# A change to a kernel

A Trainium2 kernel in raw Bass. Each change is traced through the code before it is run; then its result is given, and at the end why.

## The inputs

From the reference program:

~~~python
D_MODEL = 1024
BATCH = 1
SEQ = 512
DEPTH = 1
CHUNK = 64
N_META = 16
N_PAD = CHUNK - N_META
EPS = 1e-6
SSD_EXPAND = 2
SSD_D_INNER = SSD_EXPAND * D_MODEL
SSD_HEAD_DIM = 64
SSD_N_HEADS = SSD_D_INNER // SSD_HEAD_DIM
SSD_N_GROUPS = 8
SSD_HEADS_PER_GROUP = SSD_N_HEADS // SSD_N_GROUPS
SSD_D_STATE = 128
SSD_CONV_W = 4
SSD_CONV_DIM = SSD_D_INNER + 2 * SSD_N_GROUPS * SSD_D_STATE
SC_WIDTH = D_MODEL
SC_CONV_W = 3
N_BRANCH = 2
PEER_HEADS = 8
PEER_N_KEYS = 128
PEER_N_EXPERTS = PEER_N_KEYS * PEER_N_KEYS
PEER_D_KEY = 256
PEER_HALF = PEER_D_KEY // 2
PEER_TOPK = 16
PEER_BLOCK = CHUNK
PROJ_SIZES = (
    SSD_D_INNER,
    SSD_D_INNER,
    SSD_N_GROUPS * SSD_D_STATE,
    SSD_N_GROUPS * SSD_D_STATE,
    SSD_N_HEADS,
    SC_WIDTH,
    SC_WIDTH,
    SC_WIDTH,
    N_BRANCH * D_MODEL,
)
PROJ_TOTAL = sum(PROJ_SIZES)
N_HEADS_A = 8
N_KV_A = 2
HEAD_DIM_A = 64
WINDOW = 128
BLOCK = 128
N_HEADS_B = 8
QK_NOPE = 64
QK_ROPE = 32
V_DIM_B = 64
Q_LORA = 256
def setup_inputs(seed=0):
    out = dict(first_inputs(seed))
    for name, value in second_inputs(seed + 1).items():
        if name != "x":
            out[name + "_2"] = value
    return out
def setup_inputs(seed=0):
    import zlib
    import numpy as np
    out = dict(_drawn_inputs(seed))
    spreads = {}
    factors = {'ssd_conv_b': 3.0,
     'ssd_d': 3.41,
     'q_a_norm_2': 8.0,
     'kv_a_norm_2': 5.047,
     'post_norm_mix_2': 10.119,
     'pre_norm_mlp_2': 36.752,
     'post_norm_mlp_2': 52.94,
     'sinks_2': 7.207}
    for name, (base, spread) in spreads.items():
        noise = np.random.default_rng([zlib.crc32(name.encode()), seed]).standard_normal(out[name].shape)
        drawn = base * np.exp(spread * noise) if base else spread * noise
        out[name] = __import__('jax').numpy.asarray(drawn.astype(out[name].dtype))
    for name, factor in factors.items():
        out[name] = (out[name] * factor).astype(out[name].dtype)
    return out
~~~

## The kernel

This version passes the check below. Parts that the changes do not touch are left out, as marked.

~~~python
from collections import namedtuple
from contextlib import ExitStack
import concourse.bass as bass
import numpy as np
from concourse import mybir
F32 = mybir.dt.float32
BF16 = mybir.dt.bfloat16
I32 = mybir.dt.int32
U32 = mybir.dt.uint32
ALU = mybir.AluOpType
ACT = mybir.ActivationFunctionType
AX = mybir.AxisListType.X
ds = bass.ds
P = 128
D = 1024
KD = D // P
S = 512
NT = S // P
TT = 2
TOK = TT * P
META = 16
# ... lines 22 to 28 stand in the diff
HEADS, HDIM, GROUPS, STATE = 32, 64, 8, 128
HPG = HEADS // GROUPS
GW = HPG * HDIM
# ... lines 32 to 40 left out
PH, NKEY, TOPK = 8, 128, 16
SLOTS = PH * TOPK
HA, KVA, DA = 8, 2, 64
# ... lines 44 to 50 left out
class Chain:
    def __init__(self, eng, sem):
        self.eng, self.sem, self.n = eng, sem, 0
# ... lines 54 to 58 left out
    def link(self, ins):
        self.mark(ins)
        self.wait()
# ... lines 62 to 65 left out
def _program(nc, t, out, top):
# ... lines 67 to 72 left out
    def sem(name, keep=False):
# ... lines 74 to 93 left out
    def sbuf(ctx, name, shape, dt=F32):
        return ctx.enter_context(nc.sbuf_tensor(unique(name), shape, dt))
    def psum(ctx, name, shape, dt=F32):
        return ctx.enter_context(nc.psum_tensor(unique(name), shape, dt))
# ... lines 98 to 105 left out
    ident = sbuf(top, "ident", [P, P])
# ... lines 107 to 112 left out
    with nc.Block() as block:
        @block.gpsimd
        def _(pool):
            pool.memset(ident[:], 0.0).then_inc(const_init, 1)
# ... lines 117 to 139 left out
    block = top.enter_context(nc.Block())
# ... lines 141 to 143 left out
    def norm_turn(tag, src, gain, dst, off, load=None, meta=None, row_gain_dram=None, keep=None, turn=True,
                  bg=None, ahead=(), constants=(), ready=None):
        n_tiles = src.shape[1]
        with ExitStack() as ctx:
# ... lines 148 to 153 left out
            scale = sbuf(ctx, tag + "scale", [P, n_tiles + 1])
# ... lines 155 to 212 left out
            def _(dve):
                enter(dve)
                chain = Chain(dve, step)
                for n, (x, y, i, rows) in enumerate(parts):
# ... lines 217 to 224 left out
                    else:
                        dve.tensor_scalar(y, x, scale[0:rows, i:i + 1], None, ALU.mult).then_inc(scaled, 1)
# ... lines 227 to 292 left out
    h = sbuf(top, "h", [P, NT, D])
    part_h = [h[:, i * TT:(i + 1) * TT, :] for i in range(2)]
# ... lines 295 to 301 stand in the diff
        uT = sbuf(first, "uT", [P, KD, L])
# ... lines 303 to 313 left out
        state = sbuf(first, "state", [P, INNER])
# ... lines 315 to 319 left out
        def block_one(half, buffers, lend, bg, plans):
            M = 0 if half else META
# ... lines 322 to 325 left out
            with ExitStack() as ctx:
                z = sbuf(ctx, "z", [P, TT, INNER])
                with ExitStack() as mixed:
                    xs = sbuf(mixed, "xs", [P, TT, INNER])
                    cf = sbuf(mixed, "cf", [P, GROUPS, M + TOK])
                    dt = sbuf(mixed, "dt", [P, TT + 1, HEADS])
# ... lines 332 to 338 stand in the diff
                            conv, carry, buffers, half, bg, (small_in, 16 * SMALL_LOADS))
                    end_stage()
                    plan()
                    scan(frame, (ident, identb, upper, ones, hidden, eps),
                         z, xs, xs_meta, bt, bt_meta, bf, cf, dt, state, small.head_rows, half, bg)
                    end_stage()
                with ExitStack() as mixed:
                    yT = sbuf(mixed, "yT", [P, INNER // P, TOK])
                    plan()
                    merge(frame, ident, uT, z, yT, tiles_of(z[:]), tiles_of(u1[:]), part_h[half], small, half, bg)
# ... lines 349 to 355 stand in the diff
                end_stage()
                plan()
                route(frame, slab_loader, ident, xT, slab, chosen[half], weight[half],
                      state, small.count, bg, [f[2] for f in first], chosen_ready)
                end_stage()
        free = h[:].rearrange("p m d -> p (m d)")
# ... lines 362 to 368 stand in the diff
        block_one(1, [uT[:, i, 0:META + TOK - SC_TAPS + 1] for i in range(7)],
                  (part_h[1], tiles_of(u1[:])), bg, PLAN_ONE + (UNITS,))
# ... lines 371 to 374 left out
    def block_two(half, seen, now, plans):
# ... lines 376 to 384 left out
        with ExitStack() as ctx:
# ... lines 386 to 389 left out
            with ExitStack() as heads:
                qaT = sbuf(heads, "qaT", [P, WA // P, TOK])
                with ExitStack() as part:
                    xT = sbuf(part, "xT", [P, KD, TOK])
                    slab = [sbuf(part, f"in2_slab{i}", [P, KD, SLAB]) for i in range(2)]
# ... lines 395 to 417 left out
        with ExitStack() as ctx:
            y = sbuf(ctx, "mlp_y", [P, TT, D])
            xT = sbuf(ctx, "mlp_xT", [P, KD, TOK])
            slab = [sbuf(ctx, f"mlp_slab{i}", [P, KD, SLAB]) for i in range(2)]
# ... lines 422 to 436 left out
def project(frame, slab_loader, ident, uT, z, xs, xs_meta, bt, bt_meta, bf, cf, dt, constants, carry,
            buffers, half, bg, constants_in):
    nc, t, sem, sbuf, psum, block, enter, leave, leave_sync = frame
    M = 0 if half else META
    W = M + TOK
    A = META + TOK if half else 0
    CONV = 4 * KD
    w_in = t["w_in"][0]
    with ExitStack() as ctx:
        slab = [sbuf(ctx, f"in_slab{i}", [P, KD, SLAB]) for i in range(2)]
# ... lines 447 to 450 left out
        bank = [psum(ctx, f"product{i}", [P, 512]) for i in range(4)]
# ... lines 452 to 457 left out
        product, pre_ready = sem("product_done"), sem("conv_in_ready")
# ... lines 459 to 466 left out
        def _(sp):
            enter(sp)
            for s in range(2):
                sp.dma_start(slab[s][:], w3[:, :, O_XS + s * SLAB:O_XS + (s + 1) * SLAB]).then_inc(landed[s], 16)
# ... lines 471 to 475 left out
        def _(pe):
# ... lines 477 to 500 left out
            for m in range(TT + (M > 0)):
                rows = P if m < TT else META
                at = A + M + m * P if m < TT else 0
# ... lines 504 to 508 left out
            for s in range(INNER // SLAB):
                pe.wait_ge(landed[s % 2], 16 * (CONV // 8 + s // 2 + 1))
                for m in range(TT):
# ... lines 512 to 514 left out
                    at = A + M + m * P
# ... lines 516 to 523 left out
        def _(act):
# ... lines 525 to 534 left out
            def drain(n):
# ... lines 536 to 540 left out
                act.activation(dst[:, :, c:c + P], turned[n % 2][:, 0:TT, :], ACT.Copy).then_inc(turn_used, 1)
            for n in range(CONV + 3):
                if n < CONV:
# ... lines 544 to 551 left out
                    act.activation(pre[n % 2][:, CONV_TAPS - 1:], bank[n % 4][:, 0:W], ACT.Copy).then_inc(pre_ready, 1)
# ... lines 553 to 559 left out
            for n in range(INNER // SLAB * TT):
                s, m = n // TT, n % TT
                act.wait_ge(product, CONV + 2 * (n + 1))
                act.activation(z[:, m, s * SLAB:(s + 1) * SLAB], bank[n % 4][:], ACT.Silu).then_inc(z_used, 1)
# ... lines 564 to 567 left out
        def _(dve):
# ... lines 569 to 571 left out
                for b in pre:
                    dve.memset(b[:, 0:CONV_TAPS - 1], 0.0).then_inc(cleared, 1)
# ... lines 574 to 580 stand in the diff
                    ins = dve.scalar_tensor_tensor(a, b[:, k:k + W], taps[:, n, k:k + 1], a, ALU.mult, ALU.add)
                    if k < CONV_TAPS - 1:
# ... lines 583 to 592 left out
def scan(frame, consts, z, xs, xs_meta, bt, bt_meta, bf, cf, dt, state, rows, half, bg):
    nc, t, sem, sbuf, psum, block, enter, leave, leave_sync = frame
    ident, identb, upper, ones, hidden, eps = consts
    M = 0 if half else META
    C = TT + (M > 0)
    N = GROUPS * TT
    SETS = 1 + (M > 0)
    QUAD = 4
    QW = QUAD * GW
    FIRST = GROUPS if M else 0
    with ExitStack() as ctx:
# ... lines 604 to 613 left out
        xend = sbuf(ctx, "xend", [P, 2, QW])
        decay = [sbuf(ctx, f"decay{i}", [P, HPG, P]) for i in range(2)]
        mixer = [sbuf(ctx, f"mixer{i}", [P, HPG, P]) for i in range(2)]
        y = sbuf(ctx, "y", [P, GW])
        square = sbuf(ctx, "y_square", [P, GW])
# ... lines 619 to 629 stand in the diff
            sem(x) for x in ("dt_ready", "adt_ready", "sums_done", "left_ready", "exps_ready"))
        staged, seg_done, decay_done, mixer_ready, off_done, yo_done, state_done, y_ready = (
            sem(x) for x in ("staged", "seg_done", "decay_done", "mixer_ready", "off_done", "yo_done",
                             "state_done", "y_ready"))
# ... lines 634 to 647 left out
        def _(act):
            enter(act)
            for n, (x, y_) in enumerate(each(soft[1], soft[2])):
                act.wait_ge(abs_ready, n + 1)
                act.activation(y_, x, ACT.Exp, scale=-1.0).then_inc(exp_ready, 1)
# ... lines 653 to 670 left out
            for q in range(N + 2):
                if q < N:
                    c, g = q // GROUPS, q % GROUPS
                    act.wait_ge(seg_done, q + 1)
                    if q >= 2:
                        act.wait_ge(mixer_ready, q - 1)
                    for h in range(HPG):
                        ins = act.activation(decay[q % 2][:, h, :], seg[q % 2][:, h, :], ACT.Exp,
                                             bias=nacum[:, c, g * HPG + h:g * HPG + h + 1])
# ... lines 680 to 687 stand in the diff
        @block.vector
        def _(dve):
# ... lines 690 to 722 left out
            if M:
                dve.tensor_copy(totals[0:META, TT], v[0:META, TT]).then_inc(totals_ready, 1)
# ... lines 725 to 729 left out
            if M:
                x = heads(xs_meta[:, :], HDIM)
                chain.link(dve.tensor_tensor(x, x, per_head(soft[0][0:META, TT, :], HDIM), ALU.mult))
                dve.tensor_tensor(x, x, per_head(to_end[0:META, TT, :], HDIM), ALU.mult).then_inc(meta_ready, 1)
            def stage(quad):
# ... lines 735 to 738 left out
                d, e = heads(xdt[:, quad % 2, :], HDIM), heads(xend[:, quad % 2, :], HDIM)
                chain.link(dve.tensor_tensor(d, x, per_head(soft[0][:, c, h], HDIM), ALU.mult))
                chain.mark(dve.tensor_tensor(e, d, per_head(to_end[:, c, h], HDIM), ALU.mult))
                dve.tensor_tensor(x, x, per_head(rows[:, 2, h], HDIM), ALU.mult).then_inc(staged, 1)
# ... lines 743 to 749 stand in the diff
                dve.wait_ge(yo_done, q + 1)
                if q:
# ... lines 752 to 759 left out
            for q in range(N + 1):
                if q < N:
                    c, g = q // GROUPS, q % GROUPS
                    h, w = slice(g * HPG, (g + 1) * HPG), slice(g * GW, (g + 1) * GW)
                    dve.wait_ge(decay_done, q + 1)
# ... lines 765 to 783 stand in the diff
                dve.tensor_tensor(heads(z[:, c, :], GW), heads(z[:, c, :], GW),
                                  per_head(scale[:, c * GROUPS:(c + 1) * GROUPS], GW), ALU.mult)
# ... lines 786 to 789 left out
        def _(pe):
# ... lines 791 to 798 left out
            def begin(q):
                c, g = q // GROUPS, q % GROUPS
# ... lines 801 to 808 stand in the diff
                    a = adt[:, c, g * HPG + h:g * HPG + h + 1].to_broadcast([P, P])
                    ins = pe.matmul(seg[q % 2][:, h, :], a, upper[:], start=False, stop=h == HPG - 1,
                                    skip_group_check=True)
                ins.then_inc(seg_done, 1)
# ... lines 813 to 815 left out
                pe.wait_ge(meta_ready, 1)
# ... lines 817 to 823 stand in the diff
            def inside(q):
                pe.wait_ge(mixer_ready, q + 1)
                for h in range(HPG):
                    ins = pe.matmul(yo[q % 2][:, 0, h * HDIM:(h + 1) * HDIM], mixer[q % 2][:, h, :],
# ... lines 828 to 855 stand in the diff
        self.landed = [sem(f"rows_landed{i}", keep=True) for i in range(self.RING)]
# ... lines 857 to 865 stand in the diff
        return half, section % 2 == 0, section // 2, at
    def by_tensor(self, n):
        return sum(1 for x in self.tensor_units if x < n)
    def by_vector(self, n):
        return n - self.by_tensor(n)
    def row(self, n):
        return self.rows[:, n % self.RING, :]
    def start(self, half, u, h, chosen, weight, ready):
# ... lines 874 to 876 left out
        def _(pool):
            for n in range(half * UNITS, (half + 1) * UNITS):
                _, dot, m, at = self.place(n)
# ... lines 880 to 882 left out
                if before in self.tensor_units:
                    pool.wait_ge(self.pe_used, self.by_tensor(before + 1))
                elif before >= 0:
                    pool.wait_ge(self.rows_used, self.by_vector(before + 1))
                pool.indirect_dma_start(
                    out=self.row(n), out_offset=None, in_=self.tables[0 if dot else 1],
# ... lines 889 to 918 stand in the diff
            dots = half * UNITS + (2 * m + 1) * SLOTS
            if dots > self.goal:
                break
            act.wait_ge(self.rows_used, self.by_vector(dots))
            act.activation(self.coef[:, m, :], self.coef[:, m, :], ACT.Gelu).then_inc(self.gelu_ready, 1)
            self.active += 1
    def use(self, dve, n):
        for n in range(self.done, min(self.done + n, self.goal)):
            half, dot, m, at = self.place(n)
            u, h, weight = self.halves[half]
            if dot:
                self._dot(dve, n, u[:, m, :], self.coef[:, m, at:at + 1])
            else:
                if at == 0:
                    dve.wait_ge(self.gelu_ready, half * TT + m + 1)
                    dve.tensor_tensor(self.coef[:, m, :], self.coef[:, m, :], weight[:, m, :],
                                      ALU.mult).then_inc(self.coef_ready, 1)
                    dve.wait_ge(self.coef_ready, half * TT + m + 1)
                if n not in self.tensor_units:
                    turn = self.by_vector(n) - self.by_vector(n - at)
                    self._add(dve, n, turn, (u if turn % 2 else h)[:, m, :], self.coef[:, m, at:at + 1])
                if at == SLOTS - 1:
                    self._sum_up(dve, n + 1, u[:, m, :], h[:, m, :])
            self.done = n + 1
# ... lines 943 to 946 left out
    def _add(self, dve, n, turn, o, coef):
        dve.wait_ge(self.landed[n % self.RING], 16 * (n // self.RING + 1))
        dve.wait_ge(self.rows_used, self.by_vector(n) - 1)
        if turn == 1:
            dve.tensor_scalar(o, self.row(n), coef, None, ALU.mult).then_inc(self.rows_used, 1)
        else:
            dve.scalar_tensor_tensor(o, self.row(n), coef, o, ALU.mult, ALU.add).then_inc(self.rows_used, 1)
    def _sum_up(self, dve, end, u, h):
        shared = self.by_tensor(end) > self.by_tensor(end - SLOTS)
        dve.wait_ge(self.rows_used, self.by_vector(end))
# ... lines 957 to 963 stand in the diff
                ins = dve.tensor_tensor(o, o, self.total[side][:], ALU.add)
        ins.then_inc(self.complete, 1)
    def use_rest(self, dve):
        self.use(dve, self.goal - self.done)
def merge(frame, ident, uT, z, yT, gates, vT, h, small, half, bg):
    nc, t, sem, sbuf, psum, block, enter, leave, leave_sync = frame
# ... lines 970 to 975 left out
    with ExitStack() as ctx:
        slab = [sbuf(ctx, f"mix_slab{i}", [P, KD, SLAB]) for i in range(2)]
# ... lines 978 to 985 left out
        product = sem("mix_product_done")
# ... lines 987 to 1020 left out
        def _(pe):
# ... lines 1022 to 1040 left out
            def tiles(r, lhs, rhs, k_tiles, w, twice=False):
                if r >= 2:
                    wait_drained(pe, r - 2)
                for j in range(2):
                    for k in range(k_tiles):
                        ins = pe.matmul(pair[r % 2][:, j, 0:w], lhs(j, k), rhs(k), start=k == 0, stop=k == k_tiles - 1)
# ... lines 1047 to 1052 stand in the diff
                for q in range(2):
                    conv = (n - CONV) % 3 < 2
                    tiles(r, lambda j, k: slab[n % 2][:, k, (2 * q + j) * P:(2 * q + j + 1) * P],
# ... lines 1056 to 1080 left out
        def _(act):
            enter(act)
            act.sem_inc(gates_used, 4)
            for j in range(KI):
                act.wait_ge(turned_done, j + 1)
                act.activation(yT[:, j, :], turned[j % 4][:, 0, :], ACT.Copy,
                               scale=gain[:, j:j + 1]).then_inc(turned_used, 1)
# ... lines 1088 to 1092 left out
            for s in range(2):
                for q in range(2):
# ... lines 1095 to 1097 left out
                    act.activation(sc[:, 2 * q:2 * q + 2, :], pair[q % 2][:, :, 0:W], ACT.Copy).then_inc(sc_used, 1)
# ... lines 1099 to 1102 left out
        def _(dve):
# ... lines 1104 to 1152 left out
            for n in range(OUT, OUT + 2):
                for m in range(TT):
# ... lines 1155 to 1157 left out
                    if bg:
                        bg.use(dve, BG_MERGE[5])
# ... lines 1160 to 1166 stand in the diff
    w_q = t["peer_w_q"][0].rearrange("(k p) n -> p k n", p=P)
    Q = 2 * PH
    with ExitStack() as ctx:
# ... lines 1170 to 1173 left out
        rest = sbuf(ctx, "score_rest", [P, TT, NKEY])
        best_now = sbuf(ctx, "best_now", [P, TT, TOPK])
# ... lines 1176 to 1181 stand in the diff
        pairs = sbuf(ctx, "pairs", [P, PH, TOPK * TOPK])
        pairs_rest = sbuf(ctx, "pairs_rest", [P, PH, TOPK * TOPK])
# ... lines 1184 to 1198 stand in the diff
            enter(sp)
            sp.dma_start(keys[:], t["peer_sub_keys"][0].rearrange("h j k d -> k (h j) d")).then_inc(keys_in, 16)
            slab_loader(sp, slab, landed, scores_done, 4,
# ... lines 1202 to 1204 left out
        def _(pe):
# ... lines 1206 to 1222 left out
            for i in range(0, 2):
                for j in range(8):
# ... lines 1225 to 1228 left out
                    for k in range(KD):
                        ins = pe.matmul(product[j % 2][:, 0:TOK], slab[j // 4][:, k, c:c + P], uT[:, k, :],
                                        start=k == 0, stop=k == KD - 1)
# ... lines 1232 to 1240 stand in the diff
            enter(act)
            for b in range(Q // 4):
                act.wait_ge(turned_done, b + 1)
                act.activation(keysT[:, 4 * b:4 * b + 4, :], turned[b % 2][:], ACT.Copy).then_inc(turned_used, 1)
            act.sem_inc(q_used, 2)
            act.sem_inc(scores_used, 2)
            def drain_scores(i, j):
                act.wait_ge(scores_done, i * 8 + (j + 1))
                act.wait_ge(searched, i * 8 + (j + 1))
                act.activation(score[j % 2][:], scores[j % 2][:, 0:TT, :], ACT.Copy).then_inc(scores_used, 1)
            for i in range(0, 2):
                for j in range(8):
                    act.wait_ge(product_done, i * 8 + (j + 1))
                    act.wait_ge(scores_used, i * 8 + (j + 1))
# ... lines 1255 to 1268 stand in the diff
            enter(dve)
# ... lines 1270 to 1299 left out
            for m in range(TT):
                row = lambda x: x[:, ds(m, 1), :].rearrange("p a (h j n) -> p (a h) j n", j=2, n=TOPK)
# ... lines 1302 to 1310 left out
                dve.tensor_tensor(top_[:], top_[:], expsum[:].unsqueeze(2).to_broadcast([P, PH, TOPK]),
                                  ALU.subtract).then_inc(centred, 1)
                p = pos[:].rearrange("p h k -> p (h k)")
# ... lines 1314 to 1320 stand in the diff
                        hit, half_posf[:, half, :].unsqueeze(2).to_broadcast([P, SLOTS, TOPK]),
                        count[:].unsqueeze(1).to_broadcast([P, SLOTS, TOPK]), ALU.is_equal))
# ... lines 1323 to 1329 left out
                dve.scalar_tensor_tensor(
                    chosen[:, ds(m, 1), :].rearrange("p a n -> p (a n)"), key_no[:, 0, :], float(NKEY),
                    key_no[:, 1, :], ALU.mult, ALU.add).then_inc(chosen_ready, 1)
# ... lines 1333 to 1335 left out
                chain.link(dve.tensor_tensor(
                    weight[:, ds(m, 1), :].rearrange("p a (h k) -> p (a h) k", k=TOPK), top_[:],
                    expsum[:].unsqueeze(2).to_broadcast([P, PH, TOPK]), ALU.mult))
# ... lines 1339 to 1345 stand in the diff
LATENT = DA * KVA + Q_LORA + KV_LORA + ROPE
O2_QA = 2 * D
O2_KA = O2_QA + WA
O2_END = O2_KA + KVA * DA + LATENT
def project_two(frame, slab_loader, xT, slab, landed, gates, qaT, kaT, latent, twice, bg):
    nc, t, sem, sbuf, psum, block, enter, leave, leave_sync = frame
    w_in = t["w_in_2"][0].rearrange("(k p) n -> p k n", p=P)
    REST = O2_END - O2_KA
    with ExitStack() as ctx:
        rest = sbuf(ctx, "in2_rest", [P, KD, REST])
        twice_ready = sem("ka_twice_ready")
        bank = [psum(ctx, f"in2_product{i}", [P, 2, TOK]) for i in range(4)]
        narrow = psum(ctx, "kr_product", [P, TT, ROPE])
        rest_in, product, drained, narrow_done = (
            sem(x) for x in ("in2_rest_in", "in2_product_done", "in2_drained", "kr_done"))
        GATES, QA, KA = 8, 10, 11
        @block.sync
        def _(sp):
# ... lines 1364 to 1368 left out
            sp.dma_start(slab[0][:], w_in[:, :, O2_QA:O2_QA + SLAB]).then_inc(landed[0], 16)
# ... lines 1370 to 1408 left out
        def _(act):
            enter(act)
            act.sem_inc(drained, 4)
            for i in range(0, 2):
# ... lines 1413 to 1415 left out
                if i == 0:
                    act.wait_ge(rest_in, 16)
                    for j in range(KVA):
                        act.activation(twice[:, :, j, :].rearrange("p k (a d) -> p k a d", a=2),
                                       rest[:, :, j * DA:(j + 1) * DA].unsqueeze(2).to_broadcast([P, KD, 2, DA]),
                                       ACT.Copy).then_inc(twice_ready, 1)
            n = GATES
            for dst in [qaT[:, 0:2, :], qaT[:, 2:4, :], kaT[:]]:
                act.wait_ge(product, n + 1)
                act.activation(dst, bank[n % 4][:], ACT.Copy).then_inc(drained, 1)
# ... lines 1426 to 1442 left out
def latent_heads(frame, ident, eps, small, constants_in, latent, qbT, kbT, values, half, bg):
    nc, t, sem, sbuf, psum, block, enter, leave, leave_sync = frame
# ... lines 1445 to 1452 left out
    with ExitStack() as ctx:
# ... lines 1454 to 1459 left out
        scale = sbuf(ctx, "latent_scale", [P, TT, 2])
# ... lines 1461 to 1470 left out
        bank = [psum(ctx, f"lat_bank{i}", [P, 512]) for i in range(4)]
# ... lines 1472 to 1475 left out
        product, q_ready, kv_ready, step = (sem(x) for x in ("lat_product", "q_tm_ready", "kv_tm_ready", "rope_step"))
# ... lines 1477 to 1486 left out
        def _(act):
# ... lines 1488 to 1495 left out
            act.activation(root[:, :, 0], ss[:, :, 0], ACT.Sqrt, scale=1.0 / Q_LORA, bias=eps[:]).then_inc(rooted, 1)
            act.activation(root[:, :, 1], ss[:, :, 1], ACT.Sqrt, scale=1.0 / KV_LORA, bias=eps[:]).then_inc(rooted, 1)
            act.wait_ge(*constants_in)
            for j in range(3):
                act.wait_ge(turned_done, j + 1)
                act.activation(latT[:, j, :], lturn[j][:, 0:TT, :].rearrange("p m c -> p (m c)"), ACT.Copy,
                               scale=gain[:, j:j + 1]).then_inc(latT_ready, 1)
            act.wait_ge(reduced, 1)
            act.activation(wave[:], wave[:], ACT.Sin).then_inc(waved, 1)
            for m in range(TT):
                for side in range(2):
                    act.wait_ge(product, 4 * m + 2 + side + 1)
                    b = bank[2 + side][:].rearrange("p (h d) -> p h d", d=KVB)
                    act.activation(k_tm[:, m, 4 * side:4 * side + 4, 0:NOPE], b[:, :, 0:NOPE], ACT.Copy)
                    act.activation(values[:, m, 4 * side:4 * side + 4, :], b[:, :, NOPE:], ACT.Copy).then_inc(kv_ready, 1)
            for n in range(0, 2 * HB, 2):
                act.wait_ge(head_turned, n + 1)
                act.activation(qbT[0:QB, n // 2, :], bank[n % 4][0:QB, 0:TOK], ACT.Copy).then_inc(head_used[0], 1)
# ... lines 1514 to 1517 left out
        def _(dve):
# ... lines 1519 to 1522 left out
            for m in range(TT):
                dve.tensor_scalar(normed[:, m, 0:2, :], latent[:, m, CQ:CKV].rearrange("p (a b) -> p a b", b=P),
                                  scale[:, m, 0:1], None, ALU.mult).then_inc(scaled, 1)
# ... lines 1526 to 1562 left out
            dve.tensor_copy(k_tm[:, :, :, NOPE:], krot[:].unsqueeze(2).to_broadcast([P, TT, HB, ROPE])).then_inc(kv_dve, 1)
            if bg:
                bg.use(dve, 3)
            for m in range(TT):
                for side in range(2):
                    dve.wait_ge(product, 4 * m + side + 1)
                    dve.tensor_copy(q_tm[:, m, 4 * side:4 * side + 4, :],
                                    bank[side][:, 0:HB * QB // 2].rearrange("p (h d) -> p h d", d=QB)).then_inc(q_ready, 1)
# ... lines 1571 to 1587 left out
        def _(pe):
# ... lines 1589 to 1596 left out
            for m in range(TT):
                for side in range(2):
                    if m:
                        pe.wait_ge(q_ready, 2 * (m - 1) + side + 1)
# ... lines 1601 to 1605 left out
                for side in range(2):
                    if m:
                        pe.wait_ge(kv_ready, 2 * (m - 1) + side + 1)
                    pe.matmul(bank[2 + side][:], latT[:, 2, m * P:(m + 1) * P],
                              wkv[:, side * 512:(side + 1) * 512], start=True, stop=True).then_inc(product, 1)
# ... lines 1611 to 1622 left out
def attend(frame, consts, small, qaT, qbT, seen, outA, outB, half, bg):
    nc, t, sem, sbuf, psum, block, enter, leave, leave_sync = frame
    ident, identb, hidden = consts
    SA, SB = DA ** -0.5, QB ** -0.5
    units = [("A", m, h) for m in range(TT) for h in range(HA)] + [("B", m, h) for m in range(TT) for h in range(HB)]
    N = len(units)
# ... lines 1629 to 1632 left out
    with ExitStack() as ctx:
# ... lines 1634 to 1636 left out
        row = sbuf(ctx, "pos_row", [P, S])
# ... lines 1638 to 1645 left out
        total = sbuf(ctx, "att_sum", [P, N])
# ... lines 1647 to 1660 left out
        def _(pe):
            enter(pe)
            def scores(u):
# ... lines 1664 to 1668 left out
                side = slice(h % 2 * DA, h % 2 * DA + DA)
# ... lines 1670 to 1694 left out
            def weigh(u):
# ... lines 1696 to 1700 left out
                side = slice(h % 2 * 64, h % 2 * 64 + 64)
# ... lines 1702 to 1716 left out
        def _(act):
            enter(act)
            def exps(u):
# ... lines 1720 to 1724 left out
                if kind == "A":
                    n += 1
                    src, scale = e[u % 2][:, 0:n], SA
                else:
                    src, scale = s_bank[u % 2][:, 0:n], SB
                act.activation(p_[u % 4][:, 0:n], src, ACT.Exp, bias=nb[:, u:u + 1], scale=scale,
                               accum_out=total[:, u:u + 1]).then_inc(exp_done, 1)
            def drain(u):
# ... lines 1733 to 1736 left out
                act.activation(pT[u % 2][:, 0:n], t_bank[u % 2][:, 0:n], ACT.Copy).then_inc(pt_ready, 1)
# ... lines 1738 to 1746 left out
        def _(dve):
# ... lines 1748 to 1754 left out
            for m in range(TT):
                for k in range(2):
                    at = max(half * TT + m - 1 + k, 0)
# ... lines 1758 to 1786 left out
            def out(u):
                kind, m, h = units[u]
                dve.wait_ge(pv_done, u + 1)
                side = slice(h % 2 * 64, h % 2 * 64 + 64)
                o = outA if kind == "A" else outB
                dve.tensor_copy(o[side, h // 2, m * P:(m + 1) * P], o_bank[u % 2][side, 0:P]).then_inc(out_done, 1)
# ... lines 1793 to 1804 left out
def merge_two(frame, outA, outB, gates, mixed, bg):
    nc, t, sem, sbuf, psum, block, enter, leave, leave_sync = frame
    KW = WA // P
    with ExitStack() as ctx:
        slab = [sbuf(ctx, f"out2_slab{i}", [P, KD * SLAB]) for i in range(3)]
        bank = [psum(ctx, f"out2_product{i}", [P, 2, TOK]) for i in range(4)]
        landed = [sem(f"out2_landed{i}") for i in range(4)]
        product, used, drained = sem("out2_product_done"), sem("gated_b"), sem("out2_drained")
        w_out = t["w_out_2"][0].rearrange("(k p) n -> p k n", p=P)
        @block.sync
        def _(sp):
# ... lines 1816 to 1819 left out
            for i in range(2):
                if i:
                    sp.wait_ge(product, KD // 2)
                sp.dma_start(slab[(2 + i) % 3][:].rearrange("p (k n) -> p k n", k=KD),
                             w_out[:, :, i * SLAB:(i + 1) * SLAB]).then_inc(landed[2 + i], 16)
# ... lines 1825 to 1872 left out
        def _(act):
            enter(act)
            for n in range(KD, KD + 2 * TT):
                act.wait_ge(product, n + 1)
                i, m = (n - KD) // TT, n % TT
                act.activation(mixed[:, m, i * SLAB:(i + 1) * SLAB], bank[n % 4][:].rearrange("p a b -> p (a b)"),
                               ACT.Copy).then_inc(drained, 1)
# ... lines 1880 to 1882 left out
def norm_add(frame, tag, src, gain_dram, h, eps, bg, out=None, ready=None):
    nc, t, sem, sbuf, psum, block, enter, leave, leave_sync = frame
    with ExitStack() as ctx:
# ... lines 1886 to 1888 left out
        ss, root, scale = (sbuf(ctx, tag + x, [P, TT]) for x in ("ss", "root", "scale"))
# ... lines 1890 to 1906 left out
        def _(act):
            enter(act)
            for m in range(TT):
                act.activation(square[:], src[:, m, :], ACT.Square, accum_out=ss[:, m:m + 1]).then_inc(squared, 1)
                act.wait_ge(squared, m + 1)
                act.activation(root[:, m:m + 1], ss[:, m:m + 1], ACT.Sqrt, scale=1.0 / D, bias=eps[:]).then_inc(rooted, 1)
# ... lines 1913 to 1933 left out
def mlp(frame, slab_loader, xT, slab, landed, y, bg):
    nc, t, sem, sbuf, psum, block, enter, leave, leave_sync = frame
# ... lines 1936 to 1941 left out
    with ExitStack() as ctx:
        upT = sbuf(ctx, "upT", [P, KF, TOK])
        bank = [psum(ctx, f"mlp_up{i}", [P, 2, TOK]) for i in range(4)]
# ... lines 1945 to 1950 left out
        def _(sp):
            enter(sp)
            slab_loader(sp, up_slab, landed, up_done, 2, [(lambda s: w_up[:, :, ds(s * SLAB, SLAB)], FF // SLAB)])
            for s in range(KF // PER):
                if s < 2:
                    sp.wait_ge(up_done, 2 * (FF // SLAB + s - 1))
# ... lines 1957 to 2027 left out
~~~

## The check

Each version is built for the chip and then run in the instruction-level simulator with its race detector on. The run must end, and the outputs must be finite and agree with the reference within bounds. A version can fail by a data race, a semaphore race, a deadlock, NaN or inf, wrong values, a read of memory that it has not written, or a refusal by the build. The simulator fills memory that was never written with NaN and refuses most reads of bytes that still belong to an earlier tile.

## Change 1, to the kernel above

~~~diff
--- before.py
+++ after.py
@@ -22,7 +22,7 @@
 L = META + S
 EPS = 1e-6
 SLAB = 512
-PLAN_ONE = (140, 60, 172, 12)
+PLAN_ONE = (128, 128, 128, 8)
 PLAN_TWO = (10, 14, 86, 44, 108, 64, 12, 16)
 NEG = -1.0e30
 INNER = 2048
@@ -295,7 +295,7 @@
     u1 = sbuf(top, "u", [P, TT, D])
     chosen1, weight1 = sbuf(top, "chosen", [P, TT, SLOTS], I32), sbuf(top, "weight", [P, TT, SLOTS])
     experts = ExitStack()
-    bg = Experts(nc, t, sem, experts, block)
+    bg = Experts(nc, t, sem, experts, block, ident)
     chosen_ready = sem("chosen_ready", keep=True)
     first = ExitStack()
     with first:
@@ -332,7 +332,7 @@
                     xs_meta = bt_meta = None
                     if M:
                         xs_meta = lend[2][0:META, :]
-                        bt_meta = sbuf(mixed, "bt_meta", [META, GROUPS * STATE])
+                        bt_meta = lend[3][0:META, :]
                     bt, bf = lend[0:2]
                     plan()
                     project(frame, slab_loader, ident, uT, z, xs, xs_meta, bt, bt_meta, bf, cf, dt,
@@ -349,7 +349,7 @@
                     end_stage()
             with ExitStack() as ctx:
                 xT = uT[:, :, 0:TOK] if half else sbuf(ctx, "ffn_uT", [P, KD, TOK])
-                slab = lend[3:5] or [sbuf(ctx, f"q_slab{i}", [P, KD, SLAB])[:] for i in range(2)]
+                slab = lend[4:6] or [sbuf(ctx, f"q_slab{i}", [P, KD, SLAB])[:] for i in range(2)]
                 plan()
                 first = first_slabs("q", slab, t["peer_w_q"][0], 0)
                 norm_turn("ffn_", part_h[half], None, xT, 0, row_gain_dram=t["ln_ffn"], keep=u[half], bg=bg, ahead=first)
@@ -362,7 +362,7 @@
         ring = bg.rows[:].rearrange("p r d -> p (r d)")
         spare = [ring[:, 0:2 * D].rearrange("p (m n) -> p m n", m=TT),
                  ring[:, 2 * D:2 * D + GROUPS * (META + TOK)].rearrange("p (g n) -> p g n", g=GROUPS),
-                 ring[:, 5 * D:7 * D]] + [
+                 ring[:, 5 * D:7 * D], ring[:, 7 * D:8 * D]] + [
                      ring[:, 8 * i * D // 2:8 * (i + 1) * D // 2].rearrange("p (k n) -> p k n", k=KD) for i in range(2)]
         block_one(0, [free[:, i * 512:(i + 1) * 512] for i in range(7)], spare, None, ())
         bg.start(0, u[0], part_h[0], chosen[0], weight[0], chosen_ready)
@@ -574,7 +574,7 @@
             dve.wait_ge(*constants_in)
             for n in range(CONV):
                 if bg:
-                    bg.use(dve, 3)
+                    bg.use(dve, 4)
                 dve.wait_ge(tap_ready, n + 1)
                 a, b = acc[n % 2], pre[n % 2]
                 for k in range(1, CONV_TAPS):
@@ -619,11 +619,17 @@
         ssq = sbuf(ctx, "y_ssq", [P, N])
         root = sbuf(ctx, "y_root", [P, N])
         scale = sbuf(ctx, "y_scale", [P, N])
+        if bg:
+            bg.share_with_tensor(ctx, psum)
         sums = psum(ctx, "sums", [P, 512])
         seg = [psum(ctx, f"seg{i}", [P, HPG, P]) for i in range(2)]
-        cb = [psum(ctx, f"cb{i}", [P, 512]) for i in range(2)]
         yo = [psum(ctx, f"yo{i}", [P, 2, GW]) for i in range(2)]
-        grown = [sums, psum(ctx, "grown", [P, 512])]
+        if bg:
+            both = psum(ctx, "cb", [P, 512])
+            cb, grown = [both[:, i * P:(i + 1) * P] for i in range(2)], [sums[:, i * GW:(i + 1) * GW] for i in range(2)]
+        else:
+            cb = [psum(ctx, f"cb{i}", [P, 512])[:, 0:P] for i in range(2)]
+            grown = [x[:, 0:GW] for x in (sums, psum(ctx, "grown", [P, 512]))]
         abs_ready, exp_ready, one_ready, log_ready, a_exp = (
             sem(x) for x in ("abs_ready", "exp_ready", "one_ready", "log_ready", "a_exp"))
         dt_ready, adt_ready, sums_done, left_ready, exps_ready = (
@@ -680,8 +686,12 @@
                     ins.then_inc(decay_done, 1)
                 if q >= 2:
                     square_group(q - 2)
+                if bg:
+                    bg.diagonals(act, SETS_S + SETS_Q * q)
             act.wait_ge(squared, N)
             act.activation(root[:], ssq[:], ACT.Sqrt, scale=1.0 / GW, bias=eps[:]).then_inc(root_ready, 1)
+            if bg:
+                bg.diagonals(act, UNITS)
             leave(act)
             if bg:
                 bg.activate(act)
@@ -743,7 +753,7 @@
             stage(0)
             for g in range(FIRST):
                 dve.wait_ge(off_done, g + 1)
-                dve.tensor_copy(state[:, g * GW:(g + 1) * GW], grown[g % 2][:, 0:GW]).then_inc(state_done, 1)
+                dve.tensor_copy(state[:, g * GW:(g + 1) * GW], grown[g % 2]).then_inc(state_done, 1)
             ychain = Chain(dve, y_step)
             def finish_group(q):
                 c, g = q // GROUPS, q % GROUPS
@@ -765,19 +775,19 @@
                     if q >= 2:
                         dve.wait_ge(yo_done, q - 1)
                     dve.tensor_tensor(mixer[q % 2][:], decay[q % 2][:],
-                                      cb[q % 2][:, 0:P].unsqueeze(1).to_broadcast([P, HPG, P]),
+                                      cb[q % 2].unsqueeze(1).to_broadcast([P, HPG, P]),
                                       ALU.mult).then_inc(mixer_ready, 1)
                     dve.wait_ge(off_done, FIRST + q + 1)
                     ychain.link(dve.tensor_tensor(heads(state[:, w], HDIM), heads(state[:, w], HDIM),
                                                   per_head(whole[:, c, h], HDIM), ALU.mult))
-                    dve.tensor_tensor(state[:, w], state[:, w], grown[q % 2][:, 0:GW],
+                    dve.tensor_tensor(state[:, w], state[:, w], grown[q % 2],
                                       ALU.add).then_inc(state_done, 1)
                 if q:
                     finish_group(q - 1)
                 if q % QUAD == 1 and q // QUAD + 1 < N // QUAD:
                     stage(q // QUAD + 1)
                 if bg:
-                    bg.use(dve, 3)
+                    bg.use(dve, SETS_Q)
             dve.wait_ge(root_ready, 1)
             chain.link(dve.reciprocal(scale[:], root[:]))
             for c in range(TT):
@@ -801,8 +811,10 @@
                 if q >= 2:
                     pe.wait_ge(decay_done, q - 1)
                     pe.wait_ge(mixer_ready, q - 1)
+                if bg and q:
+                    pe.wait_ge(mixer_ready, q)
                 at = slice(M + c * P, M + (c + 1) * P)
-                pe.matmul(cb[q % 2][:, 0:P], bf[:, g, at], cf[:, g, at], start=True, stop=True)
+                pe.matmul(cb[q % 2], bf[:, g, at], cf[:, g, at], start=True, stop=True)
                 pe.matmul(seg[q % 2][:], identb[:], hidden[:].unsqueeze(1).to_broadcast([P, HPG, P]),
                           start=True, stop=False, skip_group_check=True)
                 for h in range(HPG):
@@ -817,7 +829,7 @@
             for g in range(FIRST):
                 if g >= 2:
                     pe.wait_ge(state_done, g - 1)
-                pe.matmul(grown[g % 2][:, 0:GW], bt_meta[:, g * STATE:(g + 1) * STATE],
+                pe.matmul(grown[g % 2], bt_meta[:, g * STATE:(g + 1) * STATE],
                           xs_meta[:, g * GW:(g + 1) * GW], start=True, stop=True).then_inc(off_done, 1)
             def product(x, q):
                 return x[:, q // QUAD % 2, q % QUAD * GW:(q % QUAD + 1) * GW]
@@ -828,28 +840,36 @@
                                     product(xdt, q)[:, h * HDIM:(h + 1) * HDIM], start=True, stop=True)
                 ins.then_inc(yo_done, 1)
             for q in range(N + 1):
-                if q + 1 < N:
+                if q + 1 < N and not bg:
                     begin(q + 1)
                 if q < N:
                     c, g = q // GROUPS, q % GROUPS
                     pe.wait_ge(staged, q // QUAD + 1)
                     if q >= 2:
                         pe.wait_ge(y_ready, q - 1)
-                    if FIRST + max(q - 1, 0):
-                        pe.wait_ge(state_done, FIRST + max(q - 1, 0))
+                    done = q if bg else FIRST + max(q - 1, 0)
+                    if done:
+                        pe.wait_ge(state_done, done)
                     pe.matmul(yo[q % 2][:, 1, :], cf[:, g, M + c * P:M + (c + 1) * P], state[:, g * GW:(g + 1) * GW],
                               start=True, stop=True)
-                    pe.matmul(grown[q % 2][:, 0:GW], bt[:, c, g * STATE:(g + 1) * STATE], product(xend, q),
+                    pe.matmul(grown[q % 2], bt[:, c, g * STATE:(g + 1) * STATE], product(xend, q),
                               start=True, stop=True).then_inc(off_done, 1)
+                if q + 1 < N and bg:
+                    begin(q + 1)
                 if q:
                     inside(q - 1)
+                if bg:
+                    bg.tensor_sums(pe, SETS_S + SETS_Q * q)
+            if bg:
+                bg.tensor_sums(pe, UNITS)
             leave(pe)
 UNITS = 2 * TT * SLOTS
 class Experts:
     RING = 16
-    SHARE = 64
-    def __init__(self, nc, t, sem, ctx, block):
-        self.block = block
+    DIAGS = 6
+    IN_SCAN, IN_SEARCH, IN_PAIRS, SEARCH = (1, 3, 6), (1, 3, 6), (1, 2, 4, 5, 6, 7), 72
+    def __init__(self, nc, t, sem, ctx, block, ident):
+        self.block, self.ident = block, ident
         self.tables = t["peer_u"][0], t["peer_v"][0]
         self.rows = ctx.enter_context(nc.sbuf_tensor("expert_rows", [P, self.RING, D], F32, side="right"))
         self.coef = ctx.enter_context(nc.sbuf_tensor("expert_coef", [P, TT, SLOTS], F32, side="right"))
@@ -857,9 +877,12 @@
         self.rows_used, self.gelu_ready, self.coef_ready, self.summed, self.complete, self.pe_used, self.diag_ready = (
             sem(x, keep=True) for x in ("rows_used", "gelu_ready", "coef_ready", "experts_summed", "experts_complete",
                                         "rows_used_by_pe", "diagonal_ready"))
-        self.tensor_units = [n for n in range(UNITS - self.SHARE, UNITS) if n % 2]
+        self.diag = ctx.enter_context(nc.sbuf_tensor("expert_diag", [P, self.DIAGS, P], F32, side="right"))
+        self.tensor_units = [n for n in range(SLOTS, 2 * SLOTS) if n % 8 in self.IN_SCAN]
+        self.tensor_units += [n for n in range(3 * SLOTS, 3 * SLOTS + self.SEARCH) if n % 8 in self.IN_SEARCH]
+        self.tensor_units += [n for n in range(3 * SLOTS + self.SEARCH, 4 * SLOTS) if n % 8 in self.IN_PAIRS]
         self.halves = []
-        self.goal = self.done = self.active = self.diags = self.products = 0
+        self.goal = self.done = self.active = self.diags = self.products = self.sums = self.base = 0
     def place(self, n):
         half, r = divmod(n, UNITS)
         section, at = divmod(r, SLOTS)
@@ -889,30 +912,32 @@
                     in_offset=bass.IndirectOffsetOnAxis(ap=picks[:, m * SLOTS + at:m * SLOTS + at + 1], axis=0)
                     ).then_inc(self.landed[n % self.RING], 16)
     def plan(self, n):
-        self.goal = min(self.goal + n, UNITS * len(self.halves))
-    def share_with_tensor(self, ctx, psum, ident, room):
-        self.ident = ident
-        self.diag = [room[:, i * P:(i + 1) * P] for i in range(4)]
-        self.total = [psum(ctx, f"odd_sum{i}", [P, 512]) for i in range(2)]
+        self.base, self.goal = self.goal, min(self.goal + n, UNITS * len(self.halves))
+    def share_with_tensor(self, ctx, psum):
+        self.total = [psum(ctx, f"expert_sum{i}", [P, 512]) for i in range(2)]
     def diagonals(self, act, n):
-        for k in range(self.diags, self.diags + n):
+        end = self.by_tensor(min(self.base + n, self.goal))
+        for k in range(self.diags, end):
             half, _, m, at = self.place(self.tensor_units[k])
             act.wait_ge(self.coef_ready, half * TT + m + 1)
-            if k >= 4:
-                act.wait_ge(self.pe_used, k - 3)
-            act.activation(self.diag[k % 4], self.ident[:], ACT.Copy, scale=self.coef[:, m, at:at + 1]
+            if k >= self.DIAGS:
+                act.wait_ge(self.pe_used, k - self.DIAGS + 1)
+            act.activation(self.diag[:, k % self.DIAGS, :], self.ident[:], ACT.Copy, scale=self.coef[:, m, at:at + 1]
                            ).then_inc(self.diag_ready, 1)
-        self.diags += n
-    def odd_sums(self, pe, n):
-        for k in range(self.products, self.products + n):
+        self.diags = max(self.diags, end)
+    def tensor_sums(self, pe, n):
+        end = self.by_tensor(min(self.base + n, self.goal))
+        for k in range(self.products, end):
             unit = self.tensor_units[k]
+            tile = unit // SLOTS * SLOTS
             pe.wait_ge(self.landed[unit % self.RING], 16 * (unit // self.RING + 1))
             pe.wait_ge(self.diag_ready, k + 1)
             for side in range(2):
-                ins = pe.matmul(self.total[side][:], self.diag[k % 4], self.row(unit)[:, side * 512:(side + 1) * 512],
-                                start=k == 0, stop=k == len(self.tensor_units) - 1)
+                ins = pe.matmul(self.total[side][:], self.diag[:, k % self.DIAGS, :],
+                                self.row(unit)[:, side * 512:(side + 1) * 512],
+                                start=k == self.by_tensor(tile), stop=k == self.by_tensor(tile + SLOTS) - 1)
             ins.then_inc(self.pe_used, 1)
-        self.products += n
+        self.products = max(self.products, end)
     def activate(self, act):
         while self.active < TT * len(self.halves):
             half, m = divmod(self.active, TT)
@@ -957,7 +982,8 @@
         ins = dve.tensor_tensor(h, h, u, ALU.add)
         if shared:
             ins.then_inc(self.summed, 1)
-            dve.wait_ge(self.summed, 1)
+            self.sums += 1
+            dve.wait_ge(self.summed, self.sums)
             dve.wait_ge(self.pe_used, self.by_tensor(end))
             for side in range(2):
                 o = h[:, side * 512:(side + 1) * 512]
@@ -1047,6 +1073,8 @@
                     if twice and j == 0:
                         ins.then_inc(product, 1)
                 ins.then_inc(product, 1)
+            if bg:
+                pe.wait_ge(bg.complete, 1)
             r = 0
             for n in range(CONV, SSD):
                 pe.wait_ge(landed[n % 2], 16 * (n // 2 + 1))
@@ -1160,7 +1188,7 @@
             leave(dve)
             if bg:
                 bg.use_rest(dve)
-BG_MERGE = (50, 8, 8, 10, 6, 5)
+BG_MERGE = (36, 6, 6, 8, 4, 4)
 def route(frame, slab_loader, ident, uT, slab, chosen, weight, room, count, bg,
           landed, chosen_ready):
     nc, t, sem, sbuf, psum, block, enter, leave, leave_sync = frame
@@ -1176,6 +1204,8 @@
         at_now = sbuf(ctx, "at_now", [P, TT, TOPK], U32)
         best = sbuf(ctx, "best", [P, TT, Q * TOPK])
         at = sbuf(ctx, "best_at", [P, TT, Q * TOPK])
+        if bg:
+            bg.share_with_tensor(ctx, psum)
         product = [psum(ctx, f"q_product{i}", [P, 512]) for i in range(2)]
         scores = [psum(ctx, f"scores{i}", [P, NT, NKEY]) for i in range(2)]
         turned = [psum(ctx, f"keys_turned{i}", [P, 4, P]) for i in range(2)]
@@ -1184,15 +1214,13 @@
         top_ = sbuf(ctx, "pairs_top", [P, PH, TOPK])
         pos = sbuf(ctx, "pairs_pos", [P, PH, TOPK], U32)
         half_pos = sbuf(ctx, "half_pos", [P, 2, SLOTS], U32)
-        half_posf = sbuf(ctx, "half_posf", [P, 2, SLOTS])
-        key_no = sbuf(ctx, "key_no", [P, 2, SLOTS])
+        half_posf, key_no = [room[:, i * TOK:(i + 1) * TOK].rearrange("p (k n) -> p k n", n=SLOTS) if bg
+                             else sbuf(ctx, x, [P, 2, SLOTS])[:] for i, x in enumerate(("half_posf", "key_no"))]
         expsum = sbuf(ctx, "route_expsum", [P, PH])
         keys_in = sem("keys_in")
         product_done, turned_done, turned_used = sem("q_product_done"), sem("keys_turned_done"), sem("keys_turned_used")
         q_used, scores_done, scores_used, searched = (
             sem(x) for x in ("q_used", "scores_done", "scores_used", "searched"))
-        if bg:
-            bg.share_with_tensor(ctx, psum, ident, room)
         step, centred, exped = sem("route_step"), sem("route_centred"), sem("route_exped")
         @block.sync
         def _(sp):
@@ -1232,9 +1260,11 @@
                     ins.then_inc(product_done, 1)
                     if j:
                         score_tile(i, j - 1)
+                    if bg:
+                        bg.tensor_sums(pe, SETS_J * (8 * i + j))
                 score_tile(i, 7)
             if bg:
-                bg.odd_sums(pe, bg.SHARE // 2)
+                bg.tensor_sums(pe, UNITS)
             leave(pe)
         @block.scalar
         def _(act):
@@ -1255,14 +1285,16 @@
                     act.activation(qT[j % 2], product[j % 2][:, 0:TOK], ACT.Copy).then_inc(q_used, 1)
                     if j:
                         drain_scores(i, j - 1)
+                    if bg:
+                        bg.diagonals(act, SETS_J * (8 * i + j))
                 drain_scores(i, 7)
             for m in range(TT):
                 if bg:
-                    bg.diagonals(act, (SETS_M[0] + SETS_M[1]) // 2 if m == 0 else sum(SETS_M) // 2)
+                    bg.diagonals(act, 16 * SETS_J + m * sum(SETS_M) + SETS_M[0] + SETS_M[1])
                 act.wait_ge(centred, m + 1)
                 act.activation(top_[:], top_[:], ACT.Exp).then_inc(exped, 1)
             if bg:
-                bg.diagonals(act, bg.SHARE // 2 - bg.diags)
+                bg.diagonals(act, UNITS)
             leave(act)
         @block.vector
         def _(dve):
@@ -1314,7 +1346,7 @@
                 chain.mark(dve.tensor_scalar(half_pos[:, 0, :], p, 4, None, ALU.logical_shift_right))
                 chain.mark(dve.tensor_scalar(half_pos[:, 1, :], p, 15, None, ALU.bitwise_and))
                 chain.wait()
-                chain.link(dve.tensor_copy(half_posf[:], half_pos[:]))
+                chain.link(dve.tensor_copy(half_posf, half_pos[:]))
                 for half in range(2):
                     hit = pairs[:].rearrange("p h (k n) -> p (h k) n", n=TOPK)
                     chain.link(dve.tensor_tensor(
@@ -1339,7 +1371,7 @@
             leave(dve)
             if bg:
                 bg.use_rest(dve)
-SETS_J, SETS_M = 4, (8, 8, 8, 8)
+SETS_S, SETS_Q, SETS_J, SETS_M = 5, 8, 4, (8, 8, 6, 6)
 QB, KVB = NOPE + ROPE, NOPE + VB
 Q_LORA, KV_LORA = 256, 128
 WA = HA * DA
~~~

### Trace

1. The hunks in order.
 - `PLAN_ONE` becomes (128, 128, 128, 8).
 - `Experts` receives `ident`.
 - `bt_meta` moves from SBUF of its own to `lend[3]`, ring columns 7D:8D. The query slabs become `lend[4:6]`.
 - `project` uses 4 units per trip.
 - `scan` allocates two `expert_sum` banks. With `bg`, `cb` is halved within one bank and `grown` within `sums`.
 - Act and PE in `scan` gain `diagonals` and `tensor_sums`. `begin` gains a `mixer_ready` wait and moves.
 - `Experts` gets `expert_diag` [P, 6, P], a new `tensor_units`, `base`, and a counted `summed` wait.
 - `merge` PE waits on `complete`. `BG_MERGE` shrinks.
 - `route` allocates its totals first, puts `half_posf` and `key_no` in `room`, and spreads the sums. `SETS_M` becomes (8, 8, 6, 6).

2. Plans. `UNITS` = 512. Units 0..127 are dots m=0, 128..255 adds m=0, 256..383 dots m=1, 384..511 adds m=1. The goals are 128, 256, 384, 392, 512. Tensor units are 48 in 128..255 (3 of 8), 27 in 384..455 and 42 in 456..511. Does unit 128 find its Gelu? `activate` breaks only for `dots > self.goal`, and 128 > 128 is false, so a call in `project` issues it. That call stands in left-out lines. The old goal of 140 also needed a Gelu before `project` ended, so it must exist there. Unit 384 needs the same in `merge`, whose old goal of 372 proves nothing. The four left-out lines between its Act loop and `def _(dve)` leave room for leave, test, activate and decorator. This remains a small uncertainty.

3. Lent memory in half 0. `bt` holds ring columns 0..2047, `bf` 2048..4223 (8 × 272 = 2176), `xs_meta` 5120..7167, `bt_meta` 7168..8191. `GROUPS * STATE` = 1024 matches, and nothing overlaps. The slabs at 0..8191 come into use after the scan and merge stages end. `bg.start` is given `chosen_ready`, which DVE raises in `route` of half 0 only after PE's last read of the slabs, so no gather touches the ring before then. In half 1 `lend` has two items, `lend[4:6]` is empty, and the SBUF branch is taken.

4. PSUM in `scan`. With `bg`: 2 totals + `sums` + 2 `seg` + 2 `yo` + 1 `cb` = 8 banks. Without: 1 + 2 + 2 + 2 + 1 = 8. `route` has 2 + 2 + 2 + 2 = 8. All fit.

5. Is there a bank conflict in shared `cb`? PE writes `cb[q % 2]` while DVE could read the other half. `begin(q)` now holds `pe.wait_ge(mixer_ready, q)`, so the read for q-1 has completed. For `grown`, PE at trip q waits `state_done` for `done = q`, the increment on the DVE add that reads `grown` of q-1. The Trainium skill (PSUM) says the start flag clears bits of the whole bank but not data. Each `cb` and `grown` product is a single start-and-stop matmul, so the neighbour's value survives. The expert totals accumulate in banks of their own.

6. Does the moved `begin` deadlock? PE trip q needs `state_done` q, from DVE trip q-1, which needs `off_done` q (PE trip q-1) and `decay_done` q (`begin(q-1)`, PE trip q-2). `begin(q+1)` needs `mixer_ready` q+1, from DVE trip q, whose mixer needs only `begin(q)` and Act. `y_ready` q-1 comes from `finish_group(q-2)` in DVE trip q-1, fed by `inside(q-2)` at PE trip q-1. Every edge points backwards.

7. Gather ring in `scan`. PE at trip q covers units below 133 + 8q. Landing those needs units through 116 + 8q used, which DVE reaches by trip q-2. DVE at trip q with s units used before the loop reaches 135 + 8q + s, needing tensor units through 119 + 8q + s. With s = 5 that is 124 + 8q, exactly covered by PE trip q-1 (below 125 + 8q). The value s stands in left-out lines; `SETS_S` = 5 names it.

8. Diagonals. Act at trip q needs `pe_used` up to its end minus 6, the end of trip q-2 at three per eight units. The slot is overwritten only after `self.pe_used, k - self.DIAGS + 1`. At q=0 Act waits `coef_ready` 1; its exps for q=0 are already issued, so DVE reaches the `use` of its trip 0 at the latest.

9. End of the tile in `scan`. DVE meets unit 255 in trip 15 (5 + 128 ≥ 128) and waits for `pe_used` 48. Unit 254 is tensor and PE trip 15 covers only below 253, so PE trip 16 is needed. That trip runs `inside(15)`, needing `mixer_ready` 16, posted earlier in DVE trip 15. Act trip 16 needs `y_ready` 15 from `finish_group(14)`, also before that `use`. It then issues all 48 diagonals. It closes for s up to 7; a larger hidden prefix would put the wait in trip 14 and hang.

10. Accumulation. `start` is at k = 0 for tile 128 and k = 48 for tile 384. `stop` is at 47 and 116. Unit 128 is vector turn 0, unit 130 turn 1, so `u` is initialised by `tensor_scalar` after `rows_used` 128, when every dot has read `u`. Unit 511 is tensor, but `_sum_up` stands outside the membership test. `summed` is awaited at 1, then 2. In the second half `by_tensor` is constant and `shared` is false.

11. Between stages. The 8 units in the norm stage include tensor units 385, 387 and 390, with no PE work there. The pool stalls only at 401, while DVE needs 391. `route` at j=0 has `base` 392 and end 51, so it handles these three. `complete` 1 is posted by the tile's last add, in trip 15, so the new `merge` wait is met.

12. `route` search. 392 + 64 = 456 = 384 + `SEARCH`. PE trip t covers below 392 + 4t; landing needs units through 375 + 4t, used by DVE trip t-5. DVE trip t needs tensor units through 379 + 4t, covered by PE trip t-3. Both edges point backwards.

13. `route` pairs. Before `centred` 1 Act issues diagonals below 472. DVE's first 16 units end at 471, needing 455 used. After `centred` 1 DVE needs 483, whose slot needs 467: issued. For m=1, diagonals reach below 392 + 64 + 28 + 16 = 500; DVE needs 499, whose slot needs 483. The last 12 need 495, and `bg.diagonals(act, UNITS)` closes unit 511's `pe_used` wait. 64 + 2 × 28 = 120 = 512 - 392.

14. `half_posf` and `key_no` take `state` columns 0..511. `state` was last used in the scan of half 1, an ended stage, and the old diagonals that lived there have their own tensor. `[P, 256]` rearranges to [2, 128]. Half 0 passes `bg` None and keeps its own buffers.

15. Space. `expert_diag` adds 6 × 128 × 4 = 3072 B. Half 0 gives back 4096 B of `bt_meta` in project and scan, so half 1's growth there stays under half 0's former need. Half 1 route grows 1024 B net. Merge and block two grow 3072 B, and their totals cannot be formed from the printed lines.

16. Forecast: pass. The riskiest new access is the shared `cb` bank, closed by `pe.wait_ge(mixer_ready, q)`, with the `pe_used` 48 wait in trip 15 next, closed by PE and Act trip 16. What remains is the hidden prefix count in `scan`, the Gelu call in `merge`, and space in block two.

Verdict before the run: it passes the check (chance of passing: 77 in 100).

### Result

The version passed the check. It also gave the right result on a Trainium2 chip.

## Why change 1 passed

A near version failed with a data race:

~~~text
PsumBankConflict: PSUM bank conflict (core 0): PE WRITE(cb_308) and the earlier DVE READ(cb_308) both use PSUM bank 7, partitions 0-31, and nothing orders them: the earlier instruction is DVE instruction #890 and engine PE is only synchronized with DVE instructions through #889.
Prior Instruction I-7759 : DVE TensorTensor wait:S[decay_done_321]>=1 out=[dt.float32@mixer0_294_set:[[512, 128], [1, 512]]] in=[dt.float32@decay0_292_set:[[512, 128], [1, 512]], dt.float32@cb_308_set:[[512, 128], [0, 4], [1, 128]]] op=AluOpType.mult  update:S[mixer_ready_322]++1
[cut]
~~~

From that version to this one:

~~~diff
--- before.py
+++ after.py
@@ -811,5 +811,7 @@
                 if q >= 2:
                     pe.wait_ge(decay_done, q - 1)
-                    pe.wait_ge(mixer_ready, q if bg else q - 1)
+                    pe.wait_ge(mixer_ready, q - 1)
+                if bg and q:
+                    pe.wait_ge(mixer_ready, q)
                 at = slice(M + c * P, M + (c + 1) * P)
                 pe.matmul(cb[q % 2], bf[:, g, at], cf[:, g, at], start=True, stop=True)
~~~

With `bg`, `cb` becomes two 128-column slices of one 512-column PSUM bank, `both[:, i * P:(i + 1) * P]`. PE writes the slice for q while DVE may still be reading the slice for q-1. The PSUM skill page makes two engines in one bank and quadrant a collision whatever the columns, so different slices give no protection. What protects them is `if bg and q: pe.wait_ge(mixer_ready, q)` in `begin(q)`: the q-th `mixer_ready` increment sits on the DVE multiply that reads `cb` for q-1.

The near version had `pe.wait_ge(mixer_ready, q if bg else q - 1)` inside `if q >= 2`. `begin(1)` therefore waited for nothing from DVE. Its message names a PE write of `cb_308` against an earlier DVE read of `cb_308` writing `mixer0_294`, in bank 7, with PE synchronized only through #889 while the read is #890. The read's own wait, `decay_done_321` >= 1, is `dve.wait_ge(decay_done, q + 1)` at q=0, and its output is `mixer0`, so the read is the q=0 multiply. The write is then that of `begin(1)`, the only `begin` that the two forms order differently.

In the kernel before the change each `cb` had a bank of its own, so `mixer_ready` q-1 sufficed. `grown`, also halved within `sums`, is covered by `done = q if bg` on `state_done`.

The trace in hindsight. The forecast was right. Step 5 decided it: it asked whether the other half of the `cb` bank could be in use and closed that on `mixer_ready` q, though without singling out q=1, where the near version broke. Recounted: 48 + 27 + 42 = 117 tensor units, eight banks in each `scan` branch and in `route`, and 64 + 56 = 120 units in `route`. Step 6 is wrong in one clause: the mixer of DVE trip q does not need only `begin(q)` and Act, since from q=2 it also waits for `yo_done` q-1. That comes from `inside(q-2)` in PE trip q-1, so the edge still points backwards and the conclusion stands. Steps 2, 7 and 9 rested on left-out lines: the Gelu calls and the units used before the `scan` loop. Step 15 left space in merge and block two open. The build and run settle that space fits and nothing hangs; they do not print the hidden prefix count.

To carry over. When two buffers with separate PSUM banks are packed into one bank, check every writer's wait against the latest read of the other half, including the first trip that touches the second half, where a guard such as `if q >= 2` skips the wait.
